# A change to a kernel

A Trainium2 kernel in raw Bass. Each change is traced through the code before it is run; then its result is given, and at the end why.

## The inputs

From the reference program:

~~~python
D_MODEL = 1024
BATCH = 1
SEQ = 256
DEPTH = 1
DEC_BATCH = 1
DEC_SEQ = 1024
PAST_LEN = 256
GRID_W = 64
EPS = 1e-6
D_FOURIER = 256
N_FOURIER_GROUPS = 4
D_FOURIER_GROUP = D_FOURIER // N_FOURIER_GROUPS
D_CONV = 256
CONV_WIDTH = 31
D_MLSTM = 512
N_HEADS_M = 4
HEAD_DIM_M = D_MLSTM // N_HEADS_M
N_DIRS = 2
CHUNK = 128
N_GATES = 2 * N_DIRS * N_HEADS_M
D_MIX = D_FOURIER + D_CONV + D_MLSTM
D_IN_PROJ = D_FOURIER + 2 * D_CONV + 4 * D_MLSTM + N_GATES
N_EXPERTS = 16
N_EXPERT_GROUPS = 4
EXPERTS_PER_GROUP = N_EXPERTS // N_EXPERT_GROUPS
TOP_K = 2
D_EXPERT = 256
N_MOD = 6
kernel_name = 'hybrid_fnet_conformer_mlstm_moe_diffusion_step'
~~~

The reference program's inputs, by name, type and shape:

~~~text
x_prompt: float32 [1, 256, 1024]
x_sample: float32 [1, 1024, 1024]
state_C: float32 [1, 1, 2, 4, 128, 128]
state_n: float32 [1, 1, 2, 4, 128]
state_m: float32 [1, 1, 2, 4]
c: float32 [1, 1024]
c_ctx: float32 [1024]
w_ada: float32 [1, 1024, 6144]
b_ada: float32 [1, 6144]
norm1_g: float32 [1, 1024]
norm2_g: float32 [1, 1024]
w_in: float32 [1, 1024, 2832]
w_fnet: float32 [1, 256, 256]
w_dw: float32 [1, 31, 256]
b_dw: float32 [1, 256]
conv_ln_g: float32 [1, 256]
conv_ln_b: float32 [1, 256]
w_pw: float32 [1, 256, 256]
b_gate: float32 [1, 16]
g_mh: float32 [1, 512]
w_out: float32 [1, 1024, 1024]
w_router: float32 [1024, 16]
b_router: float32 [16]
w_exp_gate: float32 [1, 16, 1024, 256]
w_exp_up: float32 [1, 16, 1024, 256]
w_exp_down: float32 [1, 16, 256, 1024]
final_g: float32 [1024]
~~~

## The kernel

This version passes the check below. Parts that the changes do not touch are left out, as marked.

~~~python
import numpy as np
import concourse.bass as bass
from concourse import mybir
from contextlib import ExitStack
F32 = mybir.dt.float32
F32R = mybir.dt.float32r
I32 = mybir.dt.int32
BF16 = mybir.dt.bfloat16
U32 = mybir.dt.uint32
ALU = mybir.AluOpType
ACT = mybir.ActivationFunctionType
AX = mybir.AxisListType
# ... lines 13 to 19 left out
HT = T // 2
HTILES = NT // 2
GW = HT // 2
NH, HD = 4, 128
# ... lines 24 to 29 left out
XA, CA, GT, QQ, KK, OO = 0, 2, 4, 6, 10, 14
NSLOT = 18
# ... lines 32 to 47 left out
def program(nc, a, o):
# ... lines 49 to 68 left out
    RB = sbuf("RB", [P, NSLOT * T])
# ... lines 70 to 82 left out
    RE = sbuf("RE", [P, 3 * T])
# ... lines 84 to 101 left out
    gcol = sbuf("gcol", [P, 4, NT, 2, NH])
# ... lines 103 to 107 left out
    PT = RB[:, :].rearrange("p (h s t) -> p h s t", h=2, s=NSLOT)
# ... lines 109 to 137 left out
    psum = ctx.enter_context(nc.psum_tensor("psum", [P, 8, 512], F32))
# ... lines 139 to 167 left out
    assert fa <= bada0
# ... lines 169 to 187 left out
    E1 = HD + 1
    Cst = RE[:, 0:4 * NH * E1].rearrange("p (c h e) -> p c h e", c=4, h=NH)
    nb = 4 * NH * E1
    t1b = RE[:, nb:nb + 2 * NH * E1].rearrange("p (b h e) -> p b h e", b=2, h=NH)
    numb = RE[:, nb + 2 * NH * E1:nb + 3 * NH * E1].rearrange("p (h e) -> p h e", h=NH)
# ... lines 193 to 245 left out
    assert mb + 4 * FE <= 19 * D and 19 * D + 2 * FE <= rb + 2 * D
# ... lines 247 to 339 left out
    ones_ok = sem("ones_ok")
# ... lines 341 to 368 left out
    st_in = sem("st_in")
    nmb_in = [sem("nmb_in0"), sem("nmb_in1")]
    e_ok = sem("e_ok")
    exp_ok = sem("exp_ok")
    s_ps = sem("s_ps")
    kt_ps = sem("kt_ps")
    inter_ps = sem("inter_ps")
    intra_ps = sem("intra_ps")
    u_ps = sem("u_ps")
    st_ok = sem("st_ok")
    kw_ok = sem("kw_ok")
    t1_ok = sem("t1_ok")
    num_ok = sem("num_ok")
    den_ok = sem("den_ok")
    h_ok = sem("h_ok")
    c_ok = sem("c_ok")
    so_ok = sem("so_ok")
    hsum_ok = sem("hsum_ok")
    hsq_ok = sem("hsq_ok")
    hrs_ok = sem("hrs_ok")
    hn_ok = sem("hn_ok")
    htr_ps = sem("htr_ps")
    mix_ok = sem("mix_ok")
    out_done = sem("out_done")
    gm_dram = nc.dram_tensor("gm_scratch", (2, NH, T), F32, kind="Internal").ap()
    dec_dram = nc.dram_tensor("dec_scratch", (2, NH, NT), F32, kind="Internal").ap()
    UNITS = []
    for i in range(TS // P):
        UNITS += [(2, 0, PT_TILES + i), (3, 1, NT - 1 - i)]
# ... lines 398 to 403 stand in the diff
    NORM_ORDER = [t for _, t in DONE if t < PT_TILES] + list(range(PT_TILES, NT))
    NORM_Q = {t: q for q, t in enumerate(NORM_ORDER)}
    assert [t for _, t in DONE[:PT_TILES]] == NORM_ORDER[:PT_TILES]
    def due(n, lag):
        last = n == NU - 1
        return [q for q, (m, _) in enumerate(DONE) if m + lag == n or (last and m + lag > n)]
    def tile_cols(t):
        h, i = divmod(t, HTILES)
        return h, slice(i * P, (i + 1) * P)
    xs_dram = nc.dram_tensor("xs_scratch", (TS, D), F32, kind="Internal").ap()
    V0 = 1 + 14
    O0 = V0 + NH
    EV = NCH - NH
    VBANK = ((4, 5, 7, 2, 0), (4, 5, 7, 0, 2))
    ADA_BANK = 6
    PASS = 4
    def evacuated(n):
        h, c = divmod(n, NCH)
        return h * EV + (c if c <= V0 else V0 if c < O0 else c - NH)
    CONV_ALL = 2 * TAPS + 2 * TAPS + 4 * TAPS
    STORED = 32 * (NT // 2)
    def mix_split(t):
        return 2 * NCH + (1 if t == 1 else HK + t if t <= MORE else HK + 2 * t - MORE + 2)
    def heads_split(t):
        return 2 * NCH + HK + 2 * t - MORE + 3
    def wout_split(k):
# ... lines 430 to 460 left out
    assert place[0] <= 3 * T and place[1] <= 4 * D and place[2] <= 4 * D
    first_hot = 2 * D + 3 * NTE
    hot12 = RE[:, first_hot:first_hot + 2 * NTE].rearrange("p (j t e) -> p t j e", j=2, e=NE)
    gfree = gcol[:, :, :, :, :].rearrange("p q t d h -> p (q t d h)")
# ... lines 465 to 470 left out
    SUMS = {t: X1_ALL + 1 + sum(q not in HELD for q in range(t)) for t in range(NT) if t not in HELD}
# ... lines 472 to 479 left out
    def _(sp):
# ... lines 481 to 554 left out
        def load_maxima(n):
            c, d, t = UNITS[n]
# ... lines 557 to 561 left out
                src = a["b_ada64"] if p0 == 64 else a["b_ada96"]
                sp.dma_start(RA[p0 + q:p0 + q + 1, bada0:bada0 + n], src.rearrange("(a n) -> a n", a=1)).then_inc(pos_in, 16)
        sp.wait_ge(mrow_ok, 2)
        for b in range(2):
            sp.dma_start(modrow_dram[:, MROWS[b][2] * P:MROWS[b][3] * P], modrow(b)).then_inc(mrow_out, 16)
        sp.wait_ge(conv, 2 * TAPS)
        sp.dma_start(CONSTB, a["tables"].partition_broadcast(P)).then_inc(tab_in, 16)
        sp.dma_start(tokid, a["tokid"]).then_inc(tab_in, 16)
        sp.dma_start(wr[:, :, :], a["w_router"]).then_inc(tab_in, 16)
        sp.wait_ge(gtr_ps, 4)
        sp.wait_ge(mrow_out, 32)
        for d in range(2):
            sp.dma_start(Cst[:, 2 + d, :, 0:HD], a["state_C"][d].rearrange("h d e -> d h e")).then_inc(st_in, 16)
            sp.dma_start(Cst[:, 2 + d, :, HD:E1], a["state_n"][d].rearrange("h (d a) -> d h a", a=1),
                         allow_slow_non_contiguous=True).then_inc(st_in, 16)
        for n in range(2, NU):
            sp.wait_ge(e_ok, n - 1)
            load_maxima(n)
            if n == 2:
                sp.wait_ge(pw_ps, 2)
                sp.wait_ge(fn_ok, JOINED)
                for k in range(4):
                    sp.dma_start(wout(k), a["w_out"][k]).then_inc(wo_in, 16)
        for c in range(2):
            last = max(n for n in range(NU) if UNITS[n][0] == c)
            sp.wait_ge(c_ok, NH * (last + 1))
# ... lines 588 to 594 stand in the diff
            src = a["x_prompt"][t * P:(t + 1) * P] if t < PT_TILES else xs_dram[(t - PT_TILES) * P:(t - PT_TILES + 1) * P]
            sp.dma_start(xr[:, t % NX], src).then_inc(x_in[t], 16)
        def store_h2(t):
            sp.wait_ge(h2_ok, 2 * (t + 1) + (1 if t == NT - 1 else 0))
            sp.dma_start(h2_dram[t * P:(t + 1) * P], h2[:, t % 2]).then_inc(h2_out[t % 2], 16)
            sp.dma_start(acc_dram[t * P:(t + 1) * P], x1[:, t % 2]).then_inc(h2_out[t % 2], 16)
        WP = WE // WPART
        def load_part(r, src, q):
            sp.dma_start(wexp[:, r * WE + q * WP:r * WE + (q + 1) * WP], src[:, q * WP:(q + 1) * WP]).then_inc(w_full, 16)
        def load_expert(r, src, came):
            if came is not None:
                sp.wait_ge(w_full, came)
            for q in range(WPART):
                load_part(r, src, q)
        sp.wait_ge(mrow_out, 32)
        sp.dma_start(ga1[:, 0], modrow_dram[0, 0:D].partition_broadcast(P)).then_inc(gate_row, 16)
        load_x(0)
        sp.dma_start(g2row, a["norm2_g"].partition_broadcast(P)).then_inc(norm_rows, 16)
        sp.dma_start(A2[:, 0], modrow_dram[0, 2 * D:3 * D].partition_broadcast(P)).then_inc(norm_rows, 16)
        sp.dma_start(B2[:, 0], modrow_dram[0, D:2 * D].partition_broadcast(P)).then_inc(norm_rows, 16)
        load_x(1)
        sp.dma_start(ga1[:, 1], modrow_dram[1, 0:D].partition_broadcast(P)).then_inc(rows_b, 16)
        sp.dma_start(A2[:, 1], modrow_dram[1, 2 * D:3 * D].partition_broadcast(P)).then_inc(rows_b, 16)
        sp.dma_start(B2[:, 1], modrow_dram[1, D:2 * D].partition_broadcast(P)).then_inc(rows_b, 16)
        sp.dma_start(shift_col[:, :], modrow_dram[1, D:2 * D].rearrange("(k p) -> p k", p=P),
                     allow_slow_non_contiguous=True).then_inc(shift_ok, 16)
# ... lines 621 to 671 left out
        for t in range(NT):
            sp.wait_ge(o_ok, t + 1)
            dst = o[0][0, t * P:(t + 1) * P] if t < PT_TILES else o[1][0, (t - PT_TILES) * P:(t - PT_TILES + 1) * P]
            if t < NT - 1:
                sp.dma_start(dst, outb[:, t % 3]).then_inc(ob_out[t % 3], 16)
                continue
# ... lines 678 to 683 left out
    def _(gp):
# ... lines 685 to 725 left out
        nc.gpsimd.memset(vaug[:, :, :, HD], 1.0).then_inc(ones_ok, 1)
        gp.wait_ge(gtr_ps, 4)
        gp.wait_ge(mrow_out, 32)
        nc.gpsimd.memset(Cst[:, 0:2], 0.0).then_inc(ones_ok, 1)
        for n, (c, d, t) in enumerate(UNITS):
# ... lines 731 to 733 left out
            nc.gpsimd.tensor_tensor(Hd[:, d, t].rearrange("p (h e) -> p h e", h=NH), numb[:, :, 0:HD],
# ... lines 735 to 805 left out
    def _(act):
        def h2_transposed(t, banks=(0, 1)):
            cols = h2T(t).rearrange("p (b k) t -> p b (k t)", b=2)
            act.wait_ge(h2tr_ps, t + 1)
            if t < NT - 1:
                nc.scalar.activation(cols, psum[:, 4:6, :], ACT.Copy).then_inc(h2T_ok, 1)
                return
            for b in banks:
                act.wait_ge(h2tr_ps, NT + b)
                nc.scalar.activation(cols[:, b], psum[:, 4 + b, :], ACT.Copy).then_inc(h2T_ok, 1)
        def logits_part(t):
            act.wait_ge(lpart_ps, t + 1)
            nc.scalar.activation(part[t % 2][:, :], psum[:, 6 if t < BATCH else 7, 256:256 + P], ACT.Copy).then_inc(lpart_ok, 1)
# ... lines 819 to 827 left out
        def row_high(b, written):
            for g in range(2):
                act.wait_ge(yb_ok, written + g)
                nc.scalar.activation(yparts[:, 0, b, HALF[g]], yb[:, (b + LATE - 1) % 2, HALF[g]], ACT.Copy).then_inc(yhi_ok, 1)
# ... lines 832 to 845 left out
        def first_rows(k):
            act.wait_ge(ada_used, 2 * (k + 1))
            rows = row1[:, 2 * k * P:2 * (k + 1) * P]
            nc.scalar.activation(rows, psum[:, 2 + k % 2, 0:2 * P], ACT.Copy).then_inc(ada_ev, 1)
# ... lines 850 to 855 left out
        def late_rows_out(h):
            act.wait_ge(ada_used, ADA_FIRST + 16 * (h + 1))
            for g in range(PASS):
                nc.scalar.activation(modrow(h)[:, g * 512:(g + 1) * 512], psum[32 * g:32 * g + 2, ADA_BANK, :], ACT.Copy).then_inc(ada_ev, 1)
        def evac_half(h):
            for k in range(KD):
# ... lines 862 to 872 left out
                for b, (c0, c1) in enumerate(((0, TP), (TP, HT))):
                    s = 0 if (h == 0 and b == 0) else 1
                    nc.scalar.activation(fbuf[:, k % 2, c0:c1], psum[:, 4 + 2 * (k % 2) + b, 0:c1 - c0], ACT.Identity,
                                         scale=sc1[:, s, k:k + 1], bias=mod[:, s, k:k + 1]).then_inc(f_ok, 1)
        def evac_chunk(n1, bank, dst):
            act.wait_ge(cm_ps, n1)
            nc.scalar.activation(dst, psum[:, bank:bank + 2, 0:GW], ACT.Copy).then_inc(cm_ev, 1)
        def slot_ap(h, s):
            if isinstance(s, int):
                return PT[:, h, s].rearrange("p (g t) -> p g t", g=2)
            return PT[:, h, bass.ds(s, 1)].rearrange("p a (g t) -> p (a g) t", g=2)
        def high(r, full, free):
            act.wait_ge(raw_full[r], full)
            if free is not None:
                act.wait_ge(cm_ps, free)
            nc.scalar.activation(spl[:, r, 0], raw[:, r], ACT.Copy).then_inc(whi_ok, 1)
# ... lines 889 to 891 left out
        for h in range(2):
# ... lines 893 to 906 left out
            cols = slice(h * HT, (h + 1) * HT)
            nc.scalar.activation(LI[:, cols].rearrange("p (g t) -> p g t", g=2), psum[0:ROWG, bank:bank + 2, 0:GW],
                                 ACT.Identity, bias=gvec[:, 0:1]).then_inc(gates_ev, 1)
            nc.scalar.activation(LF[:, cols].rearrange("p (g t) -> p g t", g=2),
                                 psum[64:64 + ROWG, bank:bank + 2, 0:GW], ACT.Copy).then_inc(cm_ev, 1)
# ... lines 912 to 920 left out
            if h == 1:
                act.wait_ge(gstep, 10)
                nc.scalar.activation(rowC, rowC, ACT.Exp, scale=-1.0).then_inc(gact, 1)
# ... lines 924 to 929 left out
            nc.scalar.activation(PT[:, h, GT:GT + 2], PT[:, h, GT:GT + 2], ACT.Sigmoid).then_inc(gt_sig, 1)
# ... lines 931 to 950 left out
            for i in range(HTILES):
# ... lines 952 to 955 left out
                nc.scalar.activation(vaug[:, h * HTILES + i, :, 0:HD], psum[:, VBANK[h][i], :].rearrange("p (j e) -> p j e", e=HD),
                                     ACT.Copy).then_inc(v_ok, 1)
# ... lines 958 to 974 left out
        for h in range(2):
            nc.scalar.activation(PT[:, h, OO:OO + 4], PT[:, h, OO:OO + 4], ACT.Sigmoid).then_inc(so_ok, 1)
        def squares(h):
# ... lines 978 to 980 left out
            for j in range(2):
                nc.scalar.activation(sq[h][:, j], PT[:, h, CA + j], ACT.Square).then_inc(sq_ok, 1)
        def gate_columns(q):
            act.wait_ge(gtr_ps, q + 1)
            src = psum[:, GBANK[q], 0:NT * ROWG].rearrange("p (t r) -> p t r", r=ROWG)
            for d in range(2):
                nc.scalar.activation(gcol[:, q, :, d, :], src[:, :, 32 * d:32 * d + NH], ACT.Copy if q == 0 else ACT.Exp)\
                    .then_inc(gcol_ok, 1)
        def conv_silu(h):
            act.wait_ge(scl_ok, h + 1)
            for j in range(2):
                nc.scalar.activation(PT[:, h, CA + j], PT[:, h, CA + j], ACT.Silu, scale=colv[:, C_LNG + j:C_LNG + j + 1],
# ... lines 993 to 995 left out
        for j in range(2):
            nc.scalar.activation(wfc[:, j].rearrange("p v c -> p (v c)"), psum[:, 4 + j, :], ACT.Copy).then_inc(ab_ok, 1)
# ... lines 998 to 1005 left out
        for h in range(2):
            act.wait_ge(rst_ok, h + 1)
            nc.scalar.activation(sq[h][:, 1], sq[h][:, 0], ACT.Exp, scale=-0.5).then_inc(rst_ok, 1)
        act.wait_ge(ab_ps, AB_P)
        nc.scalar.activation(ABp[:, :, :].rearrange("p v c -> p (v c)"), psum[:, 2, :], ACT.Copy).then_inc(ab_ok, 1)
        conv_silu(0)
        act.wait_ge(ab_ps, AB_X)
        nc.scalar.activation(ABx, psum[0:2, 0, 0:NG], ACT.Copy).then_inc(ab_ok, 1)
        for g in range(4):
            act.wait_ge(ab_ps, AB_X + g + 1)
            nc.scalar.activation(AB[:, g].rearrange("p i c -> p (i c)"), psum[:, 4 + g, :], ACT.Copy).then_inc(ab_ok, 1)
        conv_silu(1)
        act.wait_ge(yt_ps, 1)
        nc.scalar.activation(pcos_p[:, :, :], psum[:, 1, 0:2 * (P + 1)].rearrange("p (j k) -> p j k", j=2), ACT.Copy).then_inc(yt_ok, 1)
        act.wait_ge(yt_ps, 2)
        nc.scalar.activation(pcos[:, :, Q4 + 1:2 * Q4 + 1], psum[:, 2:4, 0:Q4], ACT.Copy).then_inc(yt_ok, 1)
        act.wait_ge(yt_ps, 3)
        nc.scalar.activation(pcos[:, :, 0:Q4 + 1], psum[:, 4:6, 0:Q4 + 1], ACT.Copy).then_inc(yt_ok, 1)
        act.wait_ge(wcol_ok, 3)
        def decays(n):
            c, d, t = UNITS[n]
            act.wait_ge(e_ok, n + 1)
            for hd in range(NH):
                last = nc.scalar.activation(Dm[:, n % 2, hd], Dm[:, n % 2, hd], ACT.Exp, bias=gcol[:, 0, t, d, hd:hd + 1])
            last.then_inc(exp_ok, 1)
        decays(0)
        decays(1)
        for h in range(2):
            act.wait_ge(pw_ps, h + 1)
            for j in range(2):
                b = 4 * h + 2 * j
                nc.scalar.activation(PT[:, h, CA + j].rearrange("p (g t) -> p g t", g=2), psum[:, b:b + 2, 0:GW], ACT.Copy)\
                    .then_inc(pw_ok, 1)
        def keys(n):
            c, d, t = UNITS[n]
            act.wait_ge(kt_ps, n + 1)
            if n >= 2:
                act.wait_ge(u_ps, n - 1)
            for hd in range(NH):
                nc.scalar.activation(kw[:, n % 2, hd], psum[:, 1, hd * P:(hd + 1) * P], ACT.Copy,
                                     scale=gcol[:, 2, t, d, hd:hd + 1]).then_inc(kw_ok, 1)
        def head_squares(t):
            for hd in range(NH):
                n = NH * NORM_Q[t] + hd
                if n >= 2:
                    act.wait_ge(hsq_ok, n - 1)
                junk = Hd[:, 0, t, hd * HD:(hd + 1) * HD] if t < PT_TILES else (maskf, maskb)[hd % 2][:, :]
                nc.scalar.activation(junk, Hd[:, 1, t, hd * HD:(hd + 1) * HD], ACT.Square,
# ... lines 1054 to 1066 stand in the diff
            for q in due(n, 1):
                if DONE[q][1] < PT_TILES:
                    act.wait_ge(hsum_ok, q + 1)
                    head_squares(DONE[q][1])
        def mix_high(t):
            h, cols = tile_cols(t)
            if t > 1:
                act.wait_ge(half_ps, t if t <= MORE else t + 1)
            nc.scalar.activation(mixp[:, 0], PT[:, h, 0:HK, cols], ACT.Copy).then_inc(whi_ok, 1)
        def heads_high(t):
            h, cols = tile_cols(t)
            if t == MORE:
                act.wait_ge(mod_ok, 2 * KD + 2)
                act.wait_ge(h2_ok, 2 * PT_TILES)
                for k in range(2):
                    nc.scalar.activation(heads_hi[:, k], wout(HK + k), ACT.Copy).then_inc(whi_ok, 1)
            act.wait_ge(mix_ok, NH * t + 2)
            nc.scalar.activation(headp[:, t % 2, 0], PT[:, h, QQ:QQ + 2, cols], ACT.Copy).then_inc(whi_ok, 1)
        act.wait_ge(fn_ok, JOINED)
        act.wait_ge(hsum_ok, NT)
        act.wait_ge(wo_in, 16 * HK)
        mix_high(1)
        act.wait_ge(e_ok, NU)
        head_squares(2)
        for k in range(HK):
            nc.scalar.activation(wout_hi[:, k], wout(k), ACT.Copy).then_inc(whi_ok, 1)
# ... lines 1093 to 1116 left out
        def x_chan(r, n):
            act.wait_ge(xt_ps, n)
            nc.scalar.activation(xT[:, r, SK:KD].rearrange("p k t -> p (k t)"), xbanks[:, SK * P:D], ACT.Copy)
            nc.scalar.activation(xTh[:, r].rearrange("p k t -> p (k t)"), xbanks[:, 0:SK * P], ACT.Copy).then_inc(xt_ok, 1)
        def a_high(r, n):
            act.wait_ge(at_ps, n)
            nc.scalar.activation(aTh[:, r].rearrange("p j t -> p (j t)"), psum[:, 6, 0:2 * P], ACT.Copy).then_inc(ah_ok, 1)
        def gate_high(r, blk, read):
# ... lines 1125 to 1127 left out
            if read is not None:
                act.wait_ge(gu_ps, read)
            nc.scalar.activation(gate_home[r][0], wexp[:, bass.ds(off, G_U)], ACT.Copy).then_inc(whi_ok, 1)
        def down_high(r, blk, read):
# ... lines 1132 to 1134 left out
            if read is not None:
                act.wait_ge(dn_ps, read)
            for j in range(2):
                nc.scalar.activation(down_home[r][0][:, j * D:(j + 1) * D], wexp[:, bass.ds(off + (D_U + j * D), D)], ACT.Copy)\
# ... lines 1139 to 1178 left out
    def _(pe):
# ... lines 1180 to 1214 left out
        for h in range(2):
# ... lines 1216 to 1238 left out
            def chunk(r, split, ev):
                pe.wait_ge(wlo_ok, split)
                if ev is not None:
# ... lines 1242 to 1321 left out
        def mm(out, lhsT, rhs, start=True, stop=True, **kw_):
            return nc.tensor.matmul(out, lhsT, rhs, start=start, stop=stop, **kw_)
# ... lines 1324 to 1326 left out
        for h in range(2):
            for g in range(2):
                for j in range(2):
                    last = mm(psum[:, 4 + 2 * h + g, 0:GW], onesd[:, :], PT[:, h, CA + j, g * GW:(g + 1) * GW], j == 0, j == 1)
# ... lines 1331 to 1333 left out
        for j in range(2):
            for v in range(2):
                last = mm(psum[:, 4 + j, v * NG:(v + 1) * NG], bdcs[:, v * P:(v + 1) * P], wf[:, j, :])
# ... lines 1337 to 1339 left out
        for q, row in enumerate((LF, rowW, rowD, LI)):
# ... lines 1341 to 1344 left out
        def variance(h):
            pe.wait_ge(sq_ok, 2 * (h + 1))
            for g in range(2):
                for j in range(2):
                    last = mm(psum[:, VAR_BANK[h] + g, 0:GW], onesd[:, :], sq[h][:, j, g * GW:(g + 1) * GW], j == 0, j == 1)
# ... lines 1350 to 1357 left out
        for v in range(2):
            for j in range(2):
                last = mm(psum[:, 2, v * NG:(v + 1) * NG], fold_p[:, v, j, :], wfc[:, j, v, :], j == 0, j == 1)
        last.then_inc(ab_ps, 1)
        pe.wait_ge(var_ok, 2)
        for j in range(2):
            last = mm(psum[0:2, 0, 0:NG], mirror[:, 0, j, 0:Q4 + 1:Q4], wfc[:, j, 0, :], j == 0, j == 1)
        last.then_inc(ab_ps, 1)
        for g in range(4):
            for i in range(2):
                for j in range(2):
                    last = mm(psum[:, 4 + g, i * NG:(i + 1) * NG], fold[:, g, j, i * P:(i + 1) * P], wfc[:, j, g // 2, :], j == 0, j == 1)
# ... lines 1370 to 1373 left out
        for jo in range(2):
            out, c = psum[:, 1, jo * (P + 1):(jo + 1) * (P + 1)], slice(jo * P, (jo + 1) * P)
            mm(out, ABp[:, 0, c], ctp[:, 0:P + 1], True, False)
            mm(out, ABx[:, c], ctpx, False, True)
        for jo in range(2):
            last = mm(psum[:, 1, 2 * (P + 1) + jo * (P - 1):2 * (P + 1) + (jo + 1) * (P - 1)], ABp[:, 1, jo * P:(jo + 1) * P], ctp[:, P + 1:2 * P])
        last.then_inc(yt_ps, 1)
        pe.wait_ge(ab_ok, AB_X + 2)
        for jo in range(2):
            for i in range(2):
                last = mm(psum[:, 2 + jo, 0:Q4], AB[:, 1, i, jo * P:(jo + 1) * P], ctso[:, 0, i, :], i == 0, i == 1)
        last.then_inc(yt_ps, 1)
        pe.wait_ge(ab_ok, AB_X + 3)
        for jo in range(2):
            for i in range(2):
                mm(psum[:, 4 + jo, 0:Q4 + 1], AB[:, 0, i, jo * P:(jo + 1) * P], ctse[:, i, :], i == 0, False)
            last = mm(psum[:, 4 + jo, 0:Q4 + 1], ABx[:, jo * P:(jo + 1) * P], ctsx, False, True)
        last.then_inc(yt_ps, 1)
        pe.wait_ge(ab_ok, AB_ALL)
        for jo in range(2):
            for g in range(2):
                for i in range(2):
                    last = mm(psum[:, 6 + jo, g * Q4:(g + 1) * Q4], AB[:, 2 + g, i, jo * P:(jo + 1) * P], ctso[:, 1 + g, i, :], i == 0, i == 1)
        last.then_inc(yt_ps, 1)
        def pointwise(h):
            pe.wait_ge(z_ok, 2 * (h + 1))
            for jo in range(2):
                for g in range(2):
                    for j in range(2):
                        last = mm(psum[:, 4 * h + 2 * jo + g, 0:GW], wpw[:, j, jo * P:(jo + 1) * P], PT[:, h, CA + j, g * GW:(g + 1) * GW],
                                  j == 0, j == 1)
            last.then_inc(pw_ps, 1)
        pe.wait_ge(raw_full[2], 16 * ((NADA - ADA_FIRST) // 2 + 1))
        pe.wait_ge(yt_ok, 3)
        pe.wait_ge(fn_ok, JOINED_P)
        pointwise(0)
        pe.wait_ge(fn_ok, JOINED)
        pointwise(1)
        pe.wait_ge(pw_ok, 2)
        pe.wait_ge(ones_ok, 1)
        def scores(n):
            c, d, t = UNITS[n]
            h, cols = tile_cols(t)
            if n >= 1:
                pe.wait_ge(st_ok, n)
# ... lines 1419 to 1424 stand in the diff
                last = nc.tensor.transpose(psum[:, 1, hd * P:(hd + 1) * P], PT[:, h, KK + hd, cols], ident[:, :])
            last.then_inc(kt_ps, 1)
        scores(0)
        pe.wait_ge(pw_ok, 4)
# ... lines 1429 to 1444 stand in the diff
            if n >= 1:
                pe.wait_ge(num_ok, n)
# ... lines 1447 to 1452 stand in the diff
            for hd in range(NH):
                last = mm(psum[:, 6 + hd // 2, (hd % 2) * E1:(hd % 2 + 1) * E1], kw[:, n % 2, hd], vaug[:, t, hd])
            last.then_inc(u_ps, 1)
        def heads_back(t):
            pe.wait_ge(hn_ok, NORM_Q[t] + 1)
            if t >= 1:
                pe.wait_ge(mix_ok, NH * t)
            for hd in range(NH):
                last = nc.tensor.transpose(psum[:, 7, hd * P:(hd + 1) * P], Hd[:, 1, t, hd * HD:(hd + 1) * HD], ident[:, :])
            last.then_inc(htr_ps, 1)
        def route(t):
            if t >= 1:
                pe.wait_ge(h2T_ok, t)
            for k in range(KD):
                if k % 4 == 0 and (k == 0 or t == NT - 1):
                    pe.wait_ge(h2_ok, 2 * (t + 1) if t < NT - 1 or k else 2 * t + 1)
                last = nc.tensor.transpose(psum[:, 4 + k // 4, (k % 4) * P:(k % 4 + 1) * P], h2[:, t % 2, k * P:(k + 1) * P],
                                           ident[:, :])
                if k == KD - 1 or (t == NT - 1 and k == 3):
                    last.then_inc(h2tr_ps, 1)
        def part_logits(t):
            pe.wait_ge(h2T_ok, t + 1)
            if t == BATCH:
                pe.wait_ge(mix_ok, NH * NT)
            for k in range(KD):
                if k == 4 and t == NT - 1:
                    pe.wait_ge(h2T_ok, NT + 1)
                g = 32 * (k % 4)
                last = mm(psum[g:g + 32, 6 if t < BATCH else 7, 256:256 + P], wr[:, k], h2T(t)[:, k], k < 4, k >= 4)
            last.then_inc(lpart_ps, 1)
        def logits(t):
            pe.wait_ge(lpart_ok, t + 1)
            mm(psum[:, 6 if t < BATCH else 7, t * NE:(t + 1) * NE], part[t % 2][:, :], gsum4[:, :]).then_inc(lg_ps, 1)
        MIX = (0, 1, 2, 3, QQ, QQ + 1, QQ + 2, QQ + 3)
        pe.wait_ge(wo_in, 16 * 4)
        def positions_of(t0, t1, out):
            e = slice(t0 * NE, t1 * NE)
            mm(out, upper, taken[:, e], True, False)
            return mm(out, onesd[:, :], cum[:, e], False, True)
        for t in range(NT):
            h, cols = tile_cols(t)
            if t >= 2:
# ... lines 1495 to 1501 stand in the diff
                if k == 4 and t == 0:
                    pe.wait_ge(wo_in, 16 * KD)
                    pe.wait_ge(tab_in, 48)
                if k == 4 and t >= 2 and g != 1:
                    logits(t - 2)
                if k == 6 and t >= 1 and g is None or k == 4 and g == 1:
                    route(t - 1)
                if k == 2 and g == 0:
                    pe.wait_ge(onehot, 1)
                    pe.wait_ge(const_ok, 6)
                    pe.wait_ge(tab_ok, 2)
                    positions_of(0, BATCH, psum[:, 6, 0:BATCH * NE]).then_inc(pos_ps, 1)
                if k == 4:
                    pe.wait_ge(mix_ok, NH * (t + 1))
                if k < HK and t >= 1 and g != 1:
                    pe.wait_ge(wlo_ok, wout_split(k) if t == 1 else mix_split(t))
                if k == HK and t >= MORE and g != 1:
                    pe.wait_ge(wlo_ok, heads_split(t))
                if k < HK and t >= 1:
                    parts = mixp[:, 0, k], mixp[:, 1, k], wout_hi[:, k], wout_lo[:, k]
                elif HK <= k < HK + 2 and t >= MORE:
                    parts = headp[:, t % 2, 0, k - HK], headp[:, t % 2, 1, k - HK], heads_hi[:, k - HK], heads_lo[:, k - HK]
                else:
                    parts = None
                for half in range(2) if g is None else (g,):
                    out, c = psum[:, 2 * (t % 2) + half, :], slice(half * 512, (half + 1) * 512)
                    if parts:
                        mm(out, parts[0], parts[2][:, c], k == 0, False)
                        mm(out, parts[0], parts[3][:, c], False, False)
                    else:
                        last = mm(out, PT[:, h, MIX[k], cols], wout(k)[:, c], k == 0, k == KD - 1)
                if parts:
                    for half in range(2) if g is None else (g,):
                        last = mm(psum[:, 2 * (t % 2) + half, :], parts[1], parts[2][:, half * 512:(half + 1) * 512], False, False)
                if (k == HK - 1 or (k == HK + 1 and t == MORE - 1)) and g is None:
# ... lines 1537 to 1546 left out
        mm(psum[:, 0, 0:NE], onesd[:, :], shift_row[:, :]).then_inc(shift_ok, 1)
# ... lines 1548 to 1554 left out
        mm(psum[:, 1, 0:NE], onesd[:, :], total).then_inc(pos_ps, 1)
        def per_slot(rhs, bank, n, ready):
            pe.wait_ge(onehot, ready)
            for q in range(N2):
                last = mm(psum[:, bank, 0:n * NBLK], offhot(q), rhs[:, q], q == 0, q == N2 - 1)
# ... lines 1560 to 1564 left out
        def x_trans(r, full, read):
            pe.wait_ge(xg_full[r], full)
            if read is not None:
# ... lines 1568 to 1572 left out
        def gate_up(r, blk, have, split, between=None):
# ... lines 1574 to 1577 left out
            for k in range(SK, KD):
                mm(psum[:, r, :], xT[:, r, k], wexp[:, bass.ds(off + k * 2 * FE, 2 * FE)], k == SK, False)
            if between is not None:
# ... lines 1581 to 1583 left out
            for k in range(SK):
                for xp, v in ((xTh, 0), (xTl, 0), (xTh, 1)):
                    last = mm(psum[:, r, :], xp[:, r, k], gate_home[r][v][:, k * 2 * FE:(k + 1) * 2 * FE], False,
# ... lines 1587 to 1594 left out
        def last_down(r, n, split):
            pe.wait_ge(ah_ok, n)
            pe.wait_ge(wlo_ok, split)
            for ap, v in ((aTh, 0), (aTh, 1), (aTl, 0)):
                if ap is aTl:
                    pe.wait_ge(at_ok, n)
                for g in range(2):
                    for j in range(2):
                        c = j * D + g * 512
                        last = mm(psum[:, g, :], ap[:, r, j], down_home[r][v][:, c:c + 512], ap is aTh and v == 0 and j == 0, ap is aTl and j == 1)
            last.then_inc(dn_ps, 1)
        def down(r, n, split, bank=2):
# ... lines 1607 to 1611 left out
            for g in range(2):
                for j in range(2):
                    c = j * D + g * 512
                    for ap, v in ((aTh, 0), (aTl, 0), (aTh, 1)):
                        last = mm(psum[:, bank + g, :], ap[:, r, j], down_home[r][v][:, c:c + 512], j == 0 and ap is aTh and v == 0,
# ... lines 1617 to 1632 left out
        def held_rows(t):
            pe.wait_ge(x_in[t], 64 if t == NT - 1 else 48)
            for g in range(2):
                mm(summed_rows(t)[:, g], ident[:, :], xacc[:, t, g * 512:(g + 1) * 512], True, False)
        def late_rows(t, b):
            for g in range(2):
                pe.wait_ge(yhi_ok, 2 * b + g + 1)
                pe.wait_ge(ylo_ok, 2 * b + g + 1)
                for v in range(2):
                    last = mm(summed_rows(t)[:, g], owner[:, b, t * P:(t + 1) * P], yparts[:, v, b, g * 512:(g + 1) * 512],
# ... lines 1643 to 1660 left out
    def _(dve):
# ... lines 1662 to 1688 left out
        def modulation(k):
            dve.wait_ge(cols_ps, k + 2)
            kinds = slice(k, ADA_FIRST, KD)
            cols = psum[:, 2 + k % 2, 2 * P + 4 * k:2 * P + 4 * k + 4].rearrange("p (m s) -> p s m", s=2)
            nc.vector.tensor_tensor(mod[:, :, kinds], cols, bada[:, kinds].unsqueeze(1).broadcast_to([P, 2, 2]), ALU.add).then_inc(mod_ok, 1)
# ... lines 1694 to 1723 left out
        def taps(pieces, base, i0, i1):
            m = len(pieces)
            with dve.Fori(i0, i1) as i:
                for q, (j, u, out, n) in enumerate(pieces):
# ... lines 1728 to 1798 left out
        def mix_tile(t):
            h, cols = tile_cols(t)
            dve.wait_ge(htr_ps, t + 1)
            for hd in range(NH):
                nc.vector.scalar_tensor_tensor(PT[:, h, QQ + hd, cols], psum[:, 7, hd * P:(hd + 1) * P],
                                               colv[:, C_GMH + hd:C_GMH + hd + 1], PT[:, h, OO + hd, cols],
# ... lines 1805 to 1821 left out
        nc.vector.tensor_tensor(uprompt[:, :, PAD:PAD + TP], PT[:, 0, CA:CA + 2, 0:TP], PT[:, 0, GT:GT + 2, 0:TP],
                                ALU.mult).then_inc(u_ok, 1)
        nc.vector.memset(uhead[:, :, 0:PAD], 0.0).then_inc(u_ok, 1)
        nc.vector.tensor_tensor(uhead[:, :, PAD:], PT[:, 0, CA:CA + 2, TP:HT], PT[:, 0, GT:GT + 2, TP:HT],
                                ALU.mult).then_inc(u_ok, 1)
        dve.wait_ge(u_ok, 3)
        prompt = [(j, uprompt[:, j], PT[:, 0, CA + j, 0:TP], TP) for j in range(2)]
        head = [(j, uhead[:, j], PT[:, 0, CA + j, TP:TP + HEAD], HEAD) for j in range(2)]
        rest = [p for j in range(2) for p in ((j, urest[:, j], PT[:, 0, CA + j, TP + HEAD:HT], PAD),
                                              (j, urest[:, j, PAD:], PT[:, 1, CA + j], HT))]
# ... lines 1832 to 1856 left out
        nc.vector.tensor_tensor(urest[:, :, 2 * PAD:2 * PAD + HT], PT[:, 1, CA:CA + 2], PT[:, 1, GT:GT + 2],
# ... lines 1858 to 1870 left out
        xap = PT[:, 0, XA:XA + 2, 0:TP]
        xa0, xa1 = PT[:, 0, XA:XA + 2, TP:HT], PT[:, 1, XA:XA + 2]
# ... lines 1873 to 1881 left out
        for h in range(2):
# ... lines 1883 to 1885 left out
            for j in range(2):
                x = PT[:, h, CA + j].rearrange("p (g t) -> p g t", g=2)
                nc.vector.tensor_tensor(x, x, psum[:, 4 + 2 * h:6 + 2 * h, 0:GW], ALU.subtract).then_inc(cen_ok, 1)
        dve.wait_ge(fold_ok, 12)
        for g, op in enumerate((ALU.add, ALU.subtract, ALU.subtract, ALU.add)):
# ... lines 1891 to 1897 left out
        for h in range(2):
            dve.wait_ge(rst_ok, 3 + h)
            x = PT[:, h, CA:CA + 2]
            nc.vector.tensor_tensor(x, x, sq[h][:, 1].unsqueeze(1).broadcast_to([P, 2, HT]), ALU.mult).then_inc(scl_ok, 1)
        dve.wait_ge(gcol_ok, 8)
        nc.vector.tensor_scalar(gcol[:, 2], gcol[:, 2], SCALE, None, ALU.mult).then_inc(wcol_ok, 1)
        def decay_logs(n):
            c, d, t = UNITS[n]
# ... lines 1906 to 1912 left out
        def decayed_scores(n):
            dve.wait_ge(exp_ok, n + 1)
            dve.wait_ge(s_ps, n + 1)
            if n >= 2:
                dve.wait_ge(intra_ps, n - 1)
            nc.vector.scalar_tensor_tensor(St[:, n % 2], psum[:, 0, :].rearrange("p (h t) -> p h t", h=NH), SCALE, Dm[:, n % 2],
                                           ALU.mult, ALU.mult).then_inc(st_ok, 1)
        dve.wait_ge(yt_ok, 1)
        sin_p = psum[:, 1, 2 * (P + 1):512].rearrange("p (j k) -> p j k", j=2)
        nc.vector.tensor_copy(xap[:, :, 0:P + 1:P], pcos_p[:, :, 0:P + 1:P]).then_inc(fn_ok, 1)
        nc.vector.tensor_tensor(xap[:, :, 1:P], pcos_p[:, :, 1:P], sin_p, ALU.subtract).then_inc(fn_ok, 1)
        nc.vector.tensor_tensor(xap[:, :, P + 1:TP], pcos_p[:, :, 1:P][:, :, ::-1], sin_p[:, :, ::-1], ALU.add).then_inc(fn_ok, 1)
        decay_logs(0)
        decay_logs(1)
        dve.wait_ge(yt_ps, 4)
        dve.wait_ge(yt_ok, 3)
        even, odd = pcos[:, :, 0:Q4 + 1], pcos[:, :, Q4 + 1:2 * Q4 + 1]
        sin_even, sin_odd = psum[:, 6:8, 0:Q4], psum[:, 6:8, Q4:2 * Q4]
        h0 = SPAN0 // 2
        for r, (c, sn) in enumerate(((even, sin_even), (odd, sin_odd))):
            nc.vector.tensor_tensor(xa0[:, :, r:SPAN0:2], c[:, :, 0:h0], sn[:, :, 0:h0], ALU.subtract).then_inc(fn_ok, 1)
            nc.vector.tensor_tensor(xa1[:, :, r:P:2], c[:, :, h0:Q4], sn[:, :, h0:Q4], ALU.subtract).then_inc(fn_ok, 1)
        nc.vector.tensor_copy(xa1[:, :, P:P + 1], even[:, :, Q4:Q4 + 1]).then_inc(fn_ok, 1)
        nc.vector.tensor_tensor(xa1[:, :, P + 2:HT:2], even[:, :, 1:Q4][:, :, ::-1], sin_even[:, :, 1:Q4][:, :, ::-1], ALU.add).then_inc(fn_ok, 1)
        nc.vector.tensor_tensor(xa1[:, :, P + 1:HT:2], odd[:, :, ::-1], sin_odd[:, :, ::-1], ALU.add).then_inc(fn_ok, 1)
        def head_norm(t):
            dve.wait_ge(hrs_ok, 2 * (NORM_Q[t] + 1))
            heads = Hd[:, 1, t].rearrange("p (h e) -> p h e", h=NH)
            nc.vector.tensor_tensor(heads, heads, hss[:, 2, t].unsqueeze(2).broadcast_to([P, NH, HD]), ALU.mult).then_inc(hn_ok, 1)
        decayed_scores(0)
        for n, (c, d, t) in enumerate(UNITS):
            if n + 1 < NU:
                decayed_scores(n + 1)
# ... lines 1946 to 1957 stand in the diff
            dve.wait_ge(den_ok, 3 * n + 1)
# ... lines 1959 to 1968 stand in the diff
            for q in due(n, 3):
                if DONE[q][1] < PT_TILES:
                    head_norm(DONE[q][1])
        def mix_low(t):
            h, cols = tile_cols(t)
            dve.wait_ge(whi_ok, mix_split(t))
            nc.vector.tensor_tensor(mixp[:, 1], PT[:, h, 0:HK, cols], mixp[:, 0].bitcast(F32), ALU.subtract).then_inc(wlo_ok, 1)
        def heads_low(t):
            h, cols = tile_cols(t)
            if t == MORE:
                dve.wait_ge(half_ps, MORE + 1)
                dve.wait_ge(whi_ok, heads_split(t) - 1)
                for k in range(2):
                    nc.vector.tensor_tensor(heads_lo[:, k], wout(HK + k), heads_hi[:, k].bitcast(F32), ALU.subtract).then_inc(wlo_ok, 1)
            dve.wait_ge(whi_ok, heads_split(t))
            nc.vector.tensor_tensor(headp[:, t % 2, 1], PT[:, h, QQ:QQ + 2, cols], headp[:, t % 2, 0].bitcast(F32), ALU.subtract).then_inc(wlo_ok, 1)
        dve.wait_ge(so_ok, 2)
        mix_tile(0)
        mix_low(1)
        dve.wait_ge(half_ps, 1)
        for k in range(HK):
            if k == 2:
                head_norm(2)
                mix_tile(1)
            dve.wait_ge(whi_ok, wout_split(k))
            nc.vector.tensor_tensor(wout_lo[:, k], wout(k), wout_hi[:, k].bitcast(F32), ALU.subtract).then_inc(wlo_ok, 1)
# ... lines 1995 to 2014 left out
            then(nc.vector.tensor_tensor(te(selv[:, e]), te(score[:, e]), brow.unsqueeze(1).broadcast_to([P, n, NE]), ALU.add))
            ranks(rank[:, e], selv[:, e], gt, eq)
            then(nc.vector.scalar_tensor_tensor(hot2[:, e], rank[:, e], 2.0, selv[:, e], ALU.is_lt, ALU.mult))
            then(nc.vector.tensor_reduce(gsum[:, g], grp(hot2[:, e]), AX.X, ALU.add))
            ranks(grank[:, g], gsum[:, g], gt, eq)
            then(nc.vector.tensor_scalar(gbest[:, g], grank[:, g], 0.0, None, ALU.is_equal))
            gb4 = gbest[:, g].unsqueeze(2).broadcast_to([P, n * NGRP, EPG])
            for hot, r in ((hot1, 0.0), (hot2, 1.0)):
                then(nc.vector.scalar_tensor_tensor(grp(hot[:, e]), grp(rank[:, e]), r, gb4, ALU.is_equal, ALU.mult))
            then(nc.vector.tensor_tensor(taken[:, e], hot1[:, e], hot2[:, e], ALU.add))
            for t in range(max(t0, 1), t1):
                then(nc.vector.tensor_tensor(cum[:, t * NE:(t + 1) * NE], cum[:, (t - 1) * NE:t * NE],
                                             taken[:, (t - 1) * NE:t * NE], ALU.add))
        def slots_in(t0, t1, position, prod, hot):
            q = slice(2 * t0, 2 * t1)
            n = 2 * (t1 - t0)
            pr = prod.rearrange("p (t j e) -> p t j e", j=2, e=NE)
            then(nc.vector.tensor_tensor(pr, hot12[:, t0:t1], te(position).unsqueeze(2).broadcast_to([P, t1 - t0, 2, NE]), ALU.mult))
            then(nc.vector.tensor_reduce(place_in[:, q].rearrange("p (t j) -> p t j", j=2), pr, AX.X, ALU.add))
            then(nc.vector.tensor_tensor(passed[:, 0:n], place_in[:, q].unsqueeze(2).broadcast_to([P, n, NT - 1]),
                                         b128[:, 1:NT].unsqueeze(1).broadcast_to([P, n, NT - 1]), ALU.is_ge))
            then(nc.vector.tensor_reduce(full_of[:, q], passed[:, 0:n], AX.X, ALU.add))
            then(nc.vector.scalar_tensor_tensor(offs[:, q], full_of[:, q], -float(P), place_in[:, q], ALU.mult, ALU.add))
            then(nc.vector.tensor_tensor(hot, offs[:, q].unsqueeze(2).broadcast_to([P, n, P]), iota.unsqueeze(1).broadcast_to([P, n, P]),
                                         ALU.is_equal))
        dve.wait_ge(conv, 2 * TAPS)
# ... lines 2041 to 2047 stand in the diff
        def norm_scale(q):
            nc.vector.scalar_tensor_tensor(A2[:, q], A2[:, q], 1.0, g2row, ALU.add, ALU.mult).then_inc(mod_ok, 1)
        def normed(t):
            q = 0 if t < PT_TILES else 1
            dve.wait_ge(rstd_ok, 2 * (NT + t + 1))
            if t == 0:
                dve.wait_ge(mod_ok, 2 * KD + 1)
            if t == PT_TILES:
                dve.wait_ge(mod_ok, 2 * KD + 2)
            if t >= 2:
                dve.wait_ge(h2tr_ps, t - 1)
            n = 2 * t
            for c in halves(t):
                nc.vector.scalar_tensor_tensor(h2[:, t % 2, c], x1[:, t % 2, c], ss[:, 2, t:t + 1], A2[:, q, c], ALU.mult, ALU.mult)\
                  .then_inc(h2_ok, 1)
                dve.wait_ge(h2_ok, n + 1)
                nc.vector.tensor_tensor(h2[:, t % 2, c], h2[:, t % 2, c], B2[:, q, c], ALU.add).then_inc(h2_ok, 1)
                n += 2
        def halves(t):
            return (slice(0, D),) if t < NT - 1 else (slice(0, 512), slice(512, D))
        for t in range(NT):
            q = 0 if t < PT_TILES else 1
            if t == 0:
                dve.wait_ge(htr_ps, 2)
                dve.wait_ge(gate_row, 16)
# ... lines 2073 to 2080 left out
            for i, c in enumerate(halves(t)):
# ... lines 2082 to 2120 left out
        last = NT - 1
# ... lines 2122 to 2326 left out
        for q in range(NT + LAG):
# ... lines 2328 to 2330 left out
            if t >= 0:
# ... lines 2332 to 2334 left out
                if t == NT - 1:
# ... lines 2336 to 2338 left out
                    continue
# ... lines 2340 to 2342 left out
def host_arrays(x):
    f = np.float32
    cut = np.ascontiguousarray
# ... lines 2346 to 2383 left out
    def angles(n, rows, cols):
        return 2 * np.pi * ((rows[:, None] * cols[None, :]) % n) / n
# ... lines 2386 to 2428 left out
def kernel(**inputs):
# ... lines 2430 to 2434 left out
    o = [nc.dram_tensor(f"out_{i}", s, mybir.dt.from_np(np.dtype(d)), kind="ExternalOutput").ap()
         for i, (s, d) in enumerate(OUTS)]
# ... lines 2437 to 2439 left out
~~~

## The check

Each version is built for the chip and then run in the instruction-level simulator with its race detector on. The run must end, and the outputs must be finite and agree with the reference within bounds. A version can fail by a data race, a semaphore race, a deadlock, NaN or inf, wrong values, a read of memory that it has not written, or a refusal by the build. The simulator fills memory that was never written with NaN and refuses most reads of bytes that still belong to an earlier tile.

## Change 1, to the kernel above

~~~diff
--- before.py
+++ after.py
@@ -398,6 +398,11 @@
         if i < PT_TILES:
             UNITS += [(0, 0, i), (1, 1, PT_TILES - 1 - i)]
     NU = len(UNITS)
+    WARMED = [c >= 2 or any(UNITS[m][0] == c for m in range(n)) for n, (c, d, t) in enumerate(UNITS)]
+    def carried(n):
+        return sum(WARMED[:n + 1])
+    UPDATES = max(n for n in range(NU) if any(UNITS[m][0] == UNITS[n][0] for m in range(n + 1, NU)) or UNITS[n][0] < 2) + 1
+    assert all(UNITS[n][0] >= 2 for n in range(UPDATES, NU))
     def before(n):
         return max((m for m in range(n) if UNITS[m][0] == UNITS[n][0]), default=None)
     DONE = sorted((max(n for n in range(NU) if UNITS[n][2] == t), t) for t in range(NT))
@@ -588,7 +593,8 @@
             sp.dma_start(o[2][0, 0, c].rearrange("h d e -> d h e"), Cst[:, c, :, 0:HD]).then_inc(out_done, 16)
             sp.dma_start(o[3][0, 0, c].rearrange("h (d a) -> d h a", a=1), Cst[:, c, :, HD:E1],
                          allow_slow_non_contiguous=True).then_inc(out_done, 16)
-        sp.wait_ge(u_ps, NU)
+        sp.wait_ge(u_ps, UPDATES)
+        sp.wait_ge(intra_ps, NU)
         for k in range(4, KD):
             sp.dma_start(wout(k), a["w_out"][k]).then_inc(wo_in, 16)
         def load_x(t):
@@ -1054,13 +1060,14 @@
                                      accum_out=hss[:, 0, t, hd:hd + 1]).then_inc(hsq_ok, 1)
         keys(0)
         for n, (c, d, t) in enumerate(UNITS):
-            act.wait_ge(inter_ps, n + 1)
-            if n >= 2:
-                act.wait_ge(num_ok, n - 1)
-            for hd in range(NH):
-                nc.scalar.activation(t1b[:, n % 2, hd], psum[:, 4 + hd // 2, (hd % 2) * E1:(hd % 2 + 1) * E1], ACT.Copy,
-                                     scale=gcol[:, 1, t, d, hd:hd + 1]).then_inc(t1_ok, 1)
-            if n + 1 < NU:
+            if WARMED[n]:
+                act.wait_ge(inter_ps, carried(n))
+                if n >= 2:
+                    act.wait_ge(num_ok, n - 1)
+                for hd in range(NH):
+                    nc.scalar.activation(t1b[:, n % 2, hd], psum[:, 4 + hd // 2, (hd % 2) * E1:(hd % 2 + 1) * E1], ACT.Copy,
+                                         scale=gcol[:, 1, t, d, hd:hd + 1]).then_inc(t1_ok, 1)
+            if n + 1 < UPDATES:
                 keys(n + 1)
             if n + 2 < NU:
                 decays(n + 2)
@@ -1419,6 +1426,8 @@
             for hd in range(NH):
                 last = mm(psum[:, 0, hd * P:(hd + 1) * P], PT[:, h, KK + hd, cols], PT[:, h, QQ + hd, cols])
             last.then_inc(s_ps, 1)
+            if n >= UPDATES:
+                return
             if n >= 1:
                 pe.wait_ge(kw_ok, NH * n)
             for hd in range(NH):
@@ -1429,16 +1438,16 @@
         for n, (c, d, t) in enumerate(UNITS):
             h, cols = tile_cols(t)
             m = before(n)
-            if m is None:
-                pe.wait_ge(st_in, 64)
-                pe.wait_ge(ones_ok, 2)
-            else:
-                pe.wait_ge(c_ok, NH * (m + 1))
-            if n >= 1:
-                pe.wait_ge(t1_ok, NH * n)
-            for hd in range(NH):
-                last = mm(psum[:, 4 + hd // 2, (hd % 2) * E1:(hd % 2 + 1) * E1], PT[:, h, QQ + hd, cols], Cst[:, c, hd])
-            last.then_inc(inter_ps, 1)
+            if WARMED[n]:
+                if m is None:
+                    pe.wait_ge(st_in, 64)
+                else:
+                    pe.wait_ge(c_ok, NH * (m + 1))
+                if n >= 1:
+                    pe.wait_ge(t1_ok, NH * carried(n - 1))
+                for hd in range(NH):
+                    last = mm(psum[:, 4 + hd // 2, (hd % 2) * E1:(hd % 2 + 1) * E1], PT[:, h, QQ + hd, cols], Cst[:, c, hd])
+                last.then_inc(inter_ps, 1)
             if n + 1 < NU:
                 scores(n + 1)
             pe.wait_ge(st_ok, n + 1)
@@ -1447,6 +1456,8 @@
             for hd in range(NH):
                 last = mm(psum[:, 2 + hd // 2, (hd % 2) * E1:(hd % 2 + 1) * E1], St[:, n % 2, hd], vaug[:, t, hd])
             last.then_inc(intra_ps, 1)
+            if n >= UPDATES:
+                continue
             pe.wait_ge(kw_ok, NH * (n + 1))
             if n >= 1:
                 pe.wait_ge(c_ok, NH * n)
@@ -1495,7 +1506,7 @@
                 pe.wait_ge(x1_ok, 2 * t - 3)
             for g, k in [(g, k) for g in range(2) for k in range(KD)] if t == NT - 1 else [(None, k) for k in range(KD)]:
                 if k == 2 and t == 0:
-                    pe.wait_ge(c_ok, NH * NU)
+                    pe.wait_ge(c_ok, NH * UPDATES)
                     heads_back(0)
                 if k == 5 and t == 0:
                     heads_back(1)
@@ -1946,12 +1957,16 @@
             if n + 2 < NU:
                 decay_logs(n + 2)
             dve.wait_ge(intra_ps, n + 1)
-            dve.wait_ge(t1_ok, NH * (n + 1))
+            if WARMED[n]:
+                dve.wait_ge(t1_ok, NH * carried(n))
             if n >= 1:
                 dve.wait_ge(h_ok, n)
-            nc.vector.tensor_tensor(numb[:, :, :].rearrange("p (b h) e -> p b h e", b=2),
-                                    t1b[:, n % 2].rearrange("p (b h) e -> p b h e", b=2),
-                                    psum[:, 2:4, 0:2 * E1].rearrange("p b (h e) -> p b h e", h=2), ALU.add).then_inc(num_ok, 1)
+            num = numb[:, :, :].rearrange("p (b h) e -> p b h e", b=2)
+            intra = psum[:, 2:4, 0:2 * E1].rearrange("p b (h e) -> p b h e", h=2)
+            if WARMED[n]:
+                nc.vector.tensor_tensor(num, t1b[:, n % 2].rearrange("p (b h) e -> p b h e", b=2), intra, ALU.add).then_inc(num_ok, 1)
+            else:
+                nc.vector.tensor_copy(num, intra).then_inc(num_ok, 1)
             dve.wait_ge(num_ok, n + 1)
             den = numb[:, :, HD]
             nc.vector.scalar_tensor_tensor(dens[:, 0], den, -1.0, den, ALU.mult, ALU.max).then_inc(den_ok, 1)
@@ -1959,10 +1974,11 @@
             nc.vector.tensor_tensor(dens[:, 1], dens[:, 0], gcol[:, 3, t, d], ALU.max).then_inc(den_ok, 1)
             dve.wait_ge(den_ok, 3 * n + 2)
             nc.vector.reciprocal(dens[:, 2], dens[:, 1]).then_inc(den_ok, 1)
-            dve.wait_ge(u_ps, n + 1)
+            if n < UPDATES:
+                dve.wait_ge(u_ps, n + 1)
             if n == 0:
                 dve.wait_ge(dec_ok, 1)
-            for hd in range(NH):
+            for hd in range(NH if n < UPDATES else 0):
                 nc.vector.scalar_tensor_tensor(Cst[:, c, hd], Cst[:, c, hd], dec[:, d, hd, t:t + 1],
                                                psum[:, 6 + hd // 2, (hd % 2) * E1:(hd % 2 + 1) * E1],
                                                ALU.mult, ALU.add).then_inc(c_ok, 1)
@@ -2041,7 +2057,7 @@
         then(nc.vector.memset(ties, 0.0))
         for i in range(1, EPG):
             then(nc.vector.memset(ties[:, i, 0:i], 1.0))
-        dve.wait_ge(c_ok, NH * NU)
+        dve.wait_ge(c_ok, NH * UPDATES)
         dve.wait_ge(h_ok, NU)
         then(nc.vector.memset(cum[:, 0:NE], 0.0))
         dve.wait_ge(tab_in, 48)
~~~

### Trace

**Step 1. The hunks in order.**
- Setup: adds `WARMED`, `carried(n)`, `UPDATES` and one assert.
- SP: `u_ps >= NU` becomes `u_ps >= UPDATES` and `intra_ps >= NU`, before the loads of `wout(4..7)`.
- ACT: the `t1b` copy (banks 4,5) runs only for warmed units and waits on `inter_ps` at `carried(n)`; `keys` runs only below `UPDATES`.
- PE `scores`: no transposes to bank 1 and no `kt_ps` from `UPDATES` on.
- PE loop: inter matmuls (banks 4,5) only if warmed, the `ones_ok >= 2` wait is gone, and `t1_ok` is counted by `carried`.
- PE: no u matmuls (banks 6,7) from `UPDATES` on.
- PE output phase: `c_ok` target is `NH * UPDATES`.
- DVE: `t1_ok` target changes; cold units use `tensor_copy` from banks 2,3 to `numb`.
- DVE: the `u_ps` wait and `Cst` update are limited to `n < UPDATES`.
- DVE routing setup: `c_ok` target is `NH * UPDATES`.

**Step 2. The constants.** PT_TILES=2, NT=10, TS//P=8. Units 0..7 have c = 2,3,0,1,2,3,0,1; units 8..19 alternate 2,3. NU=20. `WARMED` is false only for n=2 and 3. `carried` gives 1,2,2,2,3 for n=0..4, then 17 at n=18 and 18 at n=19. Units 16 and 17 have successors 18 and 19, so `UPDATES` = 18. The assert covers units 18 and 19, with c=2 and 3, and holds. SP stores states only for `c in range(2)`, whose last updates are units 6 and 7, with waits 28 and 32. The final c=2,3 states have no visible reader.

**Step 3. Is dropping inter at units 2 and 3 correct in value?** `Cst[:, 0:2]` is memset to 0.0, column HD included, so the inter term was zero and the numerator equals intra. The update still computes Cst*dec+u on zeros. The copy has shape [P,2,2,129] on both sides, fp32, one PSUM input on VectorE, which is legal. `WARMED` never skips a real contribution.

**Step 4. Who now orders the GpSimd memset of `Cst[:, 0:2]` before DVE's update at n=2?** The old chain was ones_ok 2, PE inter, ACT t1, DVE. It is removed. DVE at n=1 waits `h_ok >= 1` and at n=2 `h_ok >= 2`. Those follow GpSimd's `tensor_tensor` for units 0 and 1, issued after the memset. The Trainium skill's GPSIMD reference says a core starts instruction N+1 only after finishing its own share of N, and completion joins all eight cores. So completion of unit 0's product implies that every core finished its memset share. The no-barrier warning concerns a later Pool instruction reading another core's partitions, which is not this case. The first PE read of `Cst[:, 0]` is unit 6, after `c_ok >= 12`. Ordered, though indirectly.

**Step 5. State DMA for c=2,3.** PE waits `st_in >= 64` at n=0 and n=1. DVE update 0 follows `t1_ok >= 4`, hence inter 0, hence the DMAs. Vaug's ones still have `pe.wait_ge(ones_ok, 1)`.

**Step 6. Banks 4,5 and `t1b`.**
- n=0: inter_ps becomes 1, ACT waits 1, t1_ok becomes 4, DVE waits 4.
- n=1: PE waits t1_ok 4; inter_ps 2, t1_ok 8.
- n=2,3: nothing on either side.
- n=4: PE waits t1_ok 4*carried(3)=8 and c_ok 4; inter_ps 3; ACT waits 3 and num_ok 3, later than the read of `t1b[0]` at n=0; t1_ok 12, DVE waits 12.
- n=19: PE waits t1_ok 68 and c_ok 4*18=72; inter_ps 18, t1_ok 72, DVE waits 72.

All the counts meet.

**Step 7. Can the skips starve a wait in the loop?** At n=2 PE runs scores(3), which needs st_ok 3 (DVE iteration 1) and kw_ok 12 (keys(2), ACT iteration 1). At ACT iteration 2 keys(3) needs kt_ps 4 and u_ps 2. At the end, ACT iteration 16 runs keys(17), kw_ok reaches 72, and iteration 17 skips keys(18). PE scores(18) returns after s_ps 19. PE u(17) waits kw_ok 72 and c_ok 68. DVE update 17 waits u_ps 18 and takes c_ok to 72. Units 18,19 need only st_ok, num_ok, intra_ps and t1_ok. PE's `continue` skips nothing after u in that loop. No cycle is found.

**Step 8. SP's new wait, with unseen destinations.** Does intra_ps 20 with u_ps 18 cover what u_ps 20 covered? PE reads of `Cst`, `kw`, `St` and `vaug` all come no later than intra 19 on an in-order engine. Before it PE waited st_ok 20, hence exp_ok 20 and decays(19), and num_ok 19, hence DVE's numerator 18, ACT's t1(18) and every update through 17. The old c_ok 76 also covered unit 18's denominator ops; those use single-buffered `numb` and `dens` plus `gcol`, which unit 19 used outside the old wait as well. The removed accesses, keys 18,19 and updates 18,19, no longer need cover.

**Step 9. PE's weaker `c_ok >= 72` at t=0, k=2.** Bank 7 is written by heads_back(0); its last reader is update 17, covered by 72. Bank 0 at k=0 follows st_ok 20. Bank 1 was last read by keys(17), and kw_ok 72 was waited at u(17).

Could banks 2,3 at t=1 be overwritten before DVE reads intra 19? The old 80 closed that and 72 alone does not. At t=0, k=4, PE waits `mix_ok >= 4`, raised by DVE's `mix_tile(0)`, which follows the whole unit loop in a strict FIFO. So numerator 19 has finished before t=1. Banks 4,5 are next written by route(0), behind h2_ok, and DVE had passed t1_ok 72.

**Step 10. Does heads_back(0) still have its data?** It waits hn_ok 2. DONE begins (6,1),(7,0), and the norms run at DVE n=9 and 10, well before. `mix_tile(0)` overwrites QQ of tile 0, last read at unit 7. Tile 2's QQ, read at unit 19, precedes its own htr transpose on PE.

**Step 11. The DVE routing setup.** The wait of 72 covers all updates that exist. `h_ok >= 20` covers GpSimd's reads of `numb` and `dens`, and through den_ok the gcol[:, 3] read. ACT's gcol reads end with t1(19), keys(17) and decays(19), each behind a wait DVE has passed: t1_ok 72, u_ps 18, exp_ok 20.

**Step 12. ACT after the loop.** `mixp` and `wout_hi` are written after hsum_ok NT. GpSimd's unit 19 product presumably follows the reciprocal, though its waits are left out. DVE reaches that point after u_ps 18, so kw reads are over. Any hidden wait on c_ok, kw_ok, kt_ps or inter_ps with an old total would hang, but none is printed.

**Step 13. Weighing.** Counts, values and bank reuse all close. The riskiest new access is DVE's read of `Cst[:, 0]` at unit 2 without the ones_ok chain, closed by `dve.wait_ge(h_ok, n)`; next is the bank 2,3 reuse, closed by `pe.wait_ge(mix_ok, NH * (t + 1))`. The forecast is a pass, with some doubt left for unprinted lines.

Verdict before the run: it passes the check (chance of passing: 84 in 100).

### Result

The version passed the check. It also gave the right result on a Trainium2 chip.

## Why change 1 passed

A near version deadlocked:

~~~text
DeadlockException: Deadlock detected!
simulate(): machine quiescent with 25 timeline(s) still parked — deadlock:
  core 0 I-2097: parked on SemWait { wait: SyncWait { sync_type: semaphore, id: 237, ant_name: Some("inter_ps"), wait_mode: sem_ge_imm, wait_value: Some(18), wait_reg: None }, receive_overhead_ns: 4 }
  core 0 I-358: parked on SemWait { wait: SyncWait { sync_type: semaphore, id: 238, ant_name: Some("intra_ps"), wait_mode: sem_ge_imm, wait_value: Some(20), wait_reg: None }, receive_overhead_ns: 0 }
[cut]
~~~

From that version to this one:

~~~diff
--- before.py
+++ after.py
@@ -1427,4 +1427,6 @@
                 last = mm(psum[:, 0, hd * P:(hd + 1) * P], PT[:, h, KK + hd, cols], PT[:, h, QQ + hd, cols])
             last.then_inc(s_ps, 1)
+            if n >= UPDATES:
+                return
             if n >= 1:
                 pe.wait_ge(kw_ok, NH * n)
~~~

The skip could most easily have broken at its edge: PE works one unit ahead, so `scores(n + 1)` must stop its key half no earlier than ACT's `keys` and at most one unit later. With NU = 20 and `UPDATES` = 18, the last call is `keys(17)`, so `kw_ok` ends at 72.

The added `if n >= UPDATES:` and `return` in `scores` keep it right. They leave `s_ps` counting all 20 units, and drop the transposes together with `pe.wait_ge(kw_ok, NH * n)`.

The near version lacks those two lines. Its `scores(18)` still passes, because it waits for 72. Its `scores(19)`, called in PE trip 18, waits for 76, which no instruction supplies. That trip has already issued its inter matmuls, so `inter_ps` stands at 17. ACT at unit 19 waits for `carried(19)` = 18, and the message shows exactly that park. PE never reaches intra 18, so the wait for `intra_ps` at 20 cannot be met either; it matches SP's new wait. The PE park itself is not in the printed part, so that link comes from the counts.

The rule comes from the code: a wait's target may not exceed the increments left. Elsewhere the counts also meet: `carried` serves ACT, PE and DVE alike, and the cold units lose only a term that was zero.

The trace in hindsight. The forecast was right. Step 7 decided it: it notes that `scores(18)` returns after `s_ps` 19 and that `kw_ok` stops at 72, which is the near version's fault avoided. It did not spell out that the missing return would bite only at `scores(19)`, with target 76.

One sentence of step 7 is false: units 18 and 19 do not need only `st_ok`, `num_ok`, `intra_ps` and `t1_ok`. Both are warmed, so PE also waits for `c_ok` at 68 and 72, and ACT for `inter_ps` at 17 and 18, the last being the wait parked in the near version. Step 6 has the right counts for unit 19, so the forecast stands. Step 4 rests on the `h_ok` increment of the GpSimd product, whose line is left out. Step 12 says "presumably" about that product's waits and leaves hidden waits on old totals open; the completed run settles that none hung. The simulator reported no race on `Cst[:, 0:2]`, and the chip result was right, but one correct chip run does not prove the ordering.

To carry over. When a pipelined loop drops a producer's last trips, compare the final semaphore count with every remaining wait, including waits inside helpers called for unit n + 1. Here the first surplus call still passed and only the second would have hung.
